# A change to a kernel

A Trainium2 kernel in Tile. Each change is traced through the code before it is run; then its result is given, and at the end why.

## The inputs

From the reference program:

~~~python
D_MODEL = 1024
BATCH = 1
SEQ = 256
DEPTH = 2
N_MIXERS = 2
N_POOL_LAYERS = (DEPTH + 1) // 2
N_DN_LAYERS = DEPTH // 2
RMS_EPS = 1e-6
POOL_WINDOWS = (2, 4, 8, 16)
POOL_GROUPS = len(POOL_WINDOWS)
POOL_GROUP_DIM = D_MODEL // POOL_GROUPS
DN_HEAD_DIM = 128
DN_HEADS = D_MODEL // DN_HEAD_DIM
DN_KEY_DIM = DN_HEADS * DN_HEAD_DIM
DN_CONV = 4
DN_CHUNK = 64
DN_IN_DIM = 4 * DN_KEY_DIM + 2 * DN_HEADS
DENSE_FF = 2816
N_EXPERTS = 8
TOP_K = 2
EXPERT_FF = 3584
kernel_name = "hybrid_pool_gdn_moe_trunk"
_drawn_inputs = setup_inputs
def setup_inputs(seed: int = 0) -> dict:
    key = jax.random.key(seed)
    ks = jax.random.split(key, 24)
    f32 = jnp.float32
    D = D_MODEL
    NP, ND = N_POOL_LAYERS, N_DN_LAYERS
    def nrm(k, shape, fan_in):
        return jax.random.normal(k, shape, f32) * (fan_in ** -0.5)
    def gain(k, shape):
        return 1.0 + 0.05 * jax.random.normal(k, shape, f32)
    dt = jnp.exp(jax.random.uniform(ks[10], (ND, DN_HEADS), f32,
                                    minval=math.log(1e-3), maxval=math.log(1e-1)))
    return {
        "x": jax.random.normal(ks[0], (BATCH, SEQ, D), f32),
        "norm_mix_g": gain(ks[1], (DEPTH, D)),
        "norm_ffn_g": gain(ks[2], (DEPTH, D)),
        "pool_w_in": nrm(ks[3], (NP, D, D), D),
        "pool_w_group": nrm(ks[4], (NP, POOL_GROUPS, POOL_GROUP_DIM, POOL_GROUP_DIM), POOL_GROUP_DIM),
        "pool_scale": gain(ks[5], (NP, D)),
        "dn_w_in": nrm(ks[6], (ND, D, DN_IN_DIM), D),
        "dn_conv_w": nrm(ks[7], (ND, DN_CONV, 3 * DN_KEY_DIM), DN_CONV),
        "dn_a_log": jnp.log(jax.random.uniform(ks[8], (ND, DN_HEADS), f32, minval=1.0, maxval=16.0)),
        "dn_dt_bias": dt + jnp.log(-jnp.expm1(-dt)),
        "dn_norm_g": gain(ks[9], (ND, DN_HEAD_DIM)),
        "dn_w_out": nrm(ks[11], (ND, DN_KEY_DIM, D), DN_KEY_DIM),
        "ffn_w_gate": nrm(ks[12], (NP, D, DENSE_FF), D),
        "ffn_w_up": nrm(ks[13], (NP, D, DENSE_FF), D),
        "ffn_w_down": nrm(ks[14], (NP, DENSE_FF, D), DENSE_FF),
        "moe_router_w": nrm(ks[15], (ND, D, N_EXPERTS), D),
        "moe_router_b": 0.01 * jax.random.normal(ks[16], (ND, N_EXPERTS), f32),
        "moe_w_gate": nrm(ks[17], (ND, N_EXPERTS, D, EXPERT_FF), D),
        "moe_w_up": nrm(ks[18], (ND, N_EXPERTS, D, EXPERT_FF), D),
        "moe_w_down": nrm(ks[19], (ND, N_EXPERTS, EXPERT_FF, D), EXPERT_FF),
        "final_norm_g": gain(ks[20], (D,)),
    }
def setup_inputs(seed=0):
    import zlib
    import numpy as np
    out = dict(_drawn_inputs(seed))
    spreads = {}
    factors = {'moe_router_b': 2.815}
    for name, (base, spread) in spreads.items():
        noise = np.random.default_rng([zlib.crc32(name.encode()), seed]).standard_normal(out[name].shape)
        drawn = base * np.exp(spread * noise) if base else spread * noise
        out[name] = __import__('jax').numpy.asarray(drawn.astype(out[name].dtype))
    for name, factor in factors.items():
        out[name] = (out[name] * factor).astype(out[name].dtype)
    return out
~~~

## The kernel

This version passes the check below. Parts that the changes do not touch are left out, as marked.

~~~python
from contextlib import ExitStack
import numpy as np
import concourse.bass as bass
import concourse.tile as tile
from concourse import mybir
from concourse._compat import with_exitstack
F32 = mybir.dt.float32
F32R = mybir.dt.float32r
I32 = mybir.dt.int32
AF = mybir.ActivationFunctionType
ALU = mybir.AluOpType
AX = mybir.AxisListType
PSUM = bass.MemoryType.PSUM
P = 128
D = 1024
T = 256
KC = D // P
H = 8
DFF = 2816
NE = 8
EFF = 3584
NCH = EFF // 512
EPS = 1e-6
UNIT = 2048
# ... lines 25 to 27 left out
wd w0 wd*3 d1 d0*4 co w0 d1 w0 n0 d1 n0*6 d1 w1 w0 w1*2 co w2 w1 n0*4 n1*4 w1 n0 n1 n0 w3 m0 m1*2 n1 w0 w4 n1*2
m0 w5 n1*5 m1 m0 w2*2 m0 w2*2 m1 w3 co w3*2 m2*4 c0b c1b g w3 w4*4 m3 c2a w6 w7 c2b g*2 w8 m3*3 c2b m4 c2a*2 c2b
# ... lines 30 to 34 left out
m10 c10b*2 c9a*2 m11 s0 c8a qk0 s0 s1 w14 qk0 c10b w12 s1 w12*2 m11 w13 w15 w16 w12 s1 w17 m11 s0*2 q0 w18 m12*3
s1*2 w13 wm00 kd0 c10a*2 w13 w14 wm10 qk0 wm00 wm10 s1 w13 c11b s1*2 q0 m12 q0 um00 w14 m13 c10a q0 c10b w14
um00 w14 c11a s1*2 c11b q0 um10*2 kd0 r0*2 c11a*2 q0 c10a c11b m13 qk0 s1*2 c12a m13 r0*3 m13 r0 c12a r0*2 s1*2
w15*2 r0 o00 v2 m14 w15 c0a r0 c12a v2 c12b c12a r0 w19 m14 r0 o00 s1 o00 m14 c11b c12b*2 c11a v3 m14 r0*2 s1
wm01 c13a r0 c13a*2 v3 um01 w16*2 w15 wm11 kd1 c13b q0 wm11 c13b wm01 c12b kd1 o00*2 w16 um01 m15*2 r0 um11 o00
c13a um11 c13b*2 c15a r1*2 o00*2 o10 r1 m15 r0 o10 c14a q1 o00 r1*3 w16 o10*3 qk1 r1*2 qk1*2 o10 r1*2 q1*2 qk1
m15 r1*4 w17*4 o01 q1*2 o10 r1 q1 o01 o10 y00 o01 y00 y10 r1 c14b r1 c15b o11 o10 y01 q1 o01*2 y01 y11 o11*2 w18
o01*2 o11 w18*3 o01 y11 o01 w19 f o11*2 y10 y20 o11 w19*3 y20 y30*2 o11*2 f*3 cl0 f y21*2
# ... lines 43 to 48 stand in the diff
BACC = {"dynamic_dma_scratch_size": 1024}
def _constants():
    t = np.arange(P)
    loc, ch = t % 64, t // 64
    i64 = np.arange(64)
    same = (ch[:, None] == ch[None, :]).astype(np.float32)
    sw = (t + 64) % P
    cols = [
# ... lines 57 to 59 left out
        ("half0", np.repeat((ch == 0)[:, None], P, 1)),
        ("half1", np.repeat((ch == 1)[:, None], P, 1)),
        ("same", same),
        ("tri64", loc[:, None] <= i64[None, :]),
        ("far64", np.where(loc[:, None] <= i64[None, :], 0.0, -1e30)),
    ]
    i16 = np.arange(16)
    cols += [
        ("eye16", (loc % 16)[:, None] == i16[None, :]),
        ("up16", (loc[:, None] // 16 == i64[None, :] // 16) & (loc[:, None] < i64[None, :])),
        ("mask16", (loc // 16)[:, None] == np.arange(4)[None, :]),
    ]
    for b in (16, 32):
        i, j = loc[:, None], i64[None, :]
        m = (i // (2 * b) == j // (2 * b)) & ((i // b) % 2 == 1) & ((j // b) % 2 == 0)
        cols.append((f"lev{b}", m))
    cols += [
        ("before", t[:, None] < t[None, :]),
        ("iota", np.repeat(t[None, :] + 1, P, 0)),
        ("erev", np.repeat((NE - np.arange(NE))[None, :], P, 0)),
        ("row", t[:, None] + 1 + np.array([0, P, 2 * T])[None, :]),
    ]
    at, parts = {}, []
    n = 0
    for name, a in cols:
        a = np.asarray(a, np.float32)
        at[name] = (n, a.shape[1])
        n += a.shape[1]
        parts.append(a)
    return at, np.ascontiguousarray(np.concatenate(parts, 1))
def _windows():
    t, s = np.arange(T)[None, :], np.arange(T)[:, None]
    parts = []
    for w in (2, 4, 8, 16):
        a = np.where((t >= s) & (t - s < w), 1.0 / np.minimum(t + 1, w), 0.0) - (t == s)
        parts += [a[:P], a[P:, P:]]
    return np.ascontiguousarray(np.concatenate(parts, 1), np.float32)
# ... lines 97 to 106 left out
U_WIN, U_GRP, U_FFN, U_DN, U_OUT = 0, 4, 5, 5 + 33, 5 + 33 + 16
NPRE = U_OUT + 4
UPE = 42
def _layout(inp):
# ... lines 111 to 125 left out
    moe = np.empty((NE, UPE, P, UNIT), np.float32)
    for k, name in ((0, "moe_w_gate"), (2, "moe_w_up")):
        w = f(name)[0].reshape(NE, 2, 4, P, NCH, 512).transpose(0, 4, 1, 3, 2, 5)
        w = w.reshape(NE, NCH, 2, P, UNIT)
        for c in range(NCH):
            at = c * 4 + (max(c - 1, 0)) * 2 + k
            moe[:, at:at + 2] = w[:, c]
    w = f("moe_w_down")[0].reshape(NE, 14, 2, P, D).transpose(0, 1, 3, 2, 4).reshape(NE, 14, P, UNIT)
    for c in range(NCH):
        at = (c + 2) * 4 + c * 2 if c < NCH - 1 else NCH * 4 + (NCH - 1) * 2
        moe[:, at:at + 2] = w[:, 2 * c:2 * c + 2]
    prm = np.empty((P, PRM_W), np.float32)
    def put(name, a):
# ... lines 139 to 146 left out
    bc = np.stack([f("norm_mix_g")[0], f("norm_ffn_g")[0], f("norm_mix_g")[1], f("norm_ffn_g")[1],
# ... lines 148 to 153 left out
class Lane:
    def __init__(self, tc, eng, held):
        self.tc, self.eng, self.held, self.last = tc, eng, held, None
    def __getattr__(self, name):
# ... lines 158 to 160 left out
        def call(*a, **k):
            r = f(*a, **k)
            if self.held["on"]:
                self.tc.keep_in_program_order(r)
                if self.last is not None:
                    self.tc.add_manual_dep(r.ins, self.last, mybir.DependencyInfo(
# ... lines 167 to 171 left out
def trunk(ctx: ExitStack, tc, x, gcol, win, prm, bc, cst, eye, pre, moe, out):
    nc = tc.nc
    held = {"on": False}
    pe, act, dve, pool, sp = [Lane(tc, e, held) for e in (nc.tensor, nc.scalar, nc.vector, nc.gpsimd, nc.sync)]
    cp = ctx.enter_context(tc.tile_pool(name="cp", reuse_waits="tile", bufs=1))
    wp = ctx.enter_context(tc.tile_pool(name="wp", reuse_waits="tile", bufs=1))
    edge = ctx.enter_context(tc.tile_pool(name="edge", reuse_waits="tile", bufs=1, side="right"))
    dve.memset(edge.tile([P, 120], F32, name="edge"), 0.0)
    excr = ExitStack()
    cr = excr.enter_context(tc.tile_pool(name="cr", reuse_waits="tile", bufs=1, side="right"))
    store = ctx.enter_context(tc.tile_pool(name="store", bufs=1, space=bass.MemoryType.DRAM))
    kept_rows = store.tile([2 * T + 1 + P, D], F32, name="rows")
# ... lines 184 to 191 left out
    HQ = [slice(0, 512), slice(512, 1024)]
    TT = [slice(tt * P, (tt + 1) * P) for tt in range(2)]
# ... lines 194 to 196 left out
    ident = [idt]
# ... lines 198 to 200 left out
    for tt in range(2):
# ... lines 202 to 207 left out
    idr = cp.tile([P, P], F32R, name="idr")
    ber = cr.tile([P, P], F32R, name="ber")
    onr = cr.tile([P, P], F32R, name="onr")
    iota = cp.tile([P, P + NE], F32, name="iota")
    rb = cp.tile([P, NE], F32, name="rb")
    def C(name):
        if name == "ident":
            return ident[0]
        o, n = CAT[name]
        return ct[:, o:o + n]
# ... lines 218 to 222 left out
    econ = cp.tile([P, 8], F32, name="econ")
    dve.memset(econ, float(np.e))
    ring = {"n": 0, "pools": None}
    def half(raw, s, lo_eng=None, hp=None, name=("whi", "wlo"), bufs=4):
        hi, lo = [(hp or wp).tile([P, 1024], F32R, name=n_, bufs=bufs) for n_ in name]
        split(hi, lo, raw[:, s * 1024:(s + 1) * 1024], lo_eng)
        return hi, lo
    def raw_tile(dtype=F32):
        return wp.tile([P, UNIT], dtype, name="raw", bufs=RAWS["r"])
    def load(src, i, dma=1):
        k = "r"
        if ring["pools"] is not None:
            k = RING[ring["n"] % len(RING)]
            ring["n"] += 1
        if k == "r":
            raw = raw_tile()
        else:
            ring[k] = (ring.get(k, -1) + 1) % RAWS[k]
            raw = ring["pools"][k].tile([P, UNIT], F32, name=f"raw_{k}{ring[k]}")
        n = UNIT // dma
        for d in range(dma):
            sp.dma_start(raw[:, d * n:(d + 1) * n], src[i, :, d * n:(d + 1) * n])
        return raw
    def unit(src, i, dma=1, lo_engs=(None, None)):
        raw = load(src, i, dma)
        return [half(raw, s, lo_engs[s]) for s in range(2)]
    def split(dst_hi, dst_lo, src, lo_eng=None):
        hi = act.copy(dst_hi, src)
        lo = (lo_eng or dve).tensor_tensor(dst_lo, src, dst_hi.bitcast(F32), op=ALU.subtract)
        return hi, lo
    def flat(a):
        return a.rearrange("p a b -> p (a b)")
    def rstd(dst, ss, scale, n=1):
# ... lines 256 to 269 left out
    def ws_cols(o, parts, c, xh, xl):
        for kc in range(KC):
            hi, lo = parts[kc // 4]
# ... lines 273 to 278 left out
    np_ = es.enter_context(tc.tile_pool(name="np", reuse_waits="tile", bufs=1))
    eso, exr, esf = ExitStack(), ExitStack(), ExitStack()
    xr = exr.enter_context(tc.tile_pool(name="xr", reuse_waits="tile", bufs=1, side="right"))
    late = [xr.tile([P, 2, 2, T], F32R, name="XX0")]
    szA = xr.tile([P, 2, 4, P], F32, name="szA")
    late.append(xr.tile([P, 2, 2, T], F32R, name="XX1"))
    fm = esf.enter_context(tc.tile_pool(name="fm", reuse_waits="tile", bufs=1))
# ... lines 286 to 289 left out
    def hidden(f, gu, dst):
        sg = fm.tile([P, T], F32, name="sg", bufs=2)
        dve.tensor_mul(sg, gu[:, 0, :], rrow)
        act.activation(sg, sg, AF.Silu)
        hm = fm.tile([P, T], F32, name="hm", bufs=2)
# ... lines 295 to 297 left out
    with tc.tile_pool(name="pps", reuse_waits="tile", bufs=1, space=PSUM) as ps, \
            tc.tile_pool(name="pm", reuse_waits="tile", bufs=1) as pm:
# ... lines 300 to 313 left out
            return ps.tile([P, 2, 256], F32, name="tp", bufs=2)
# ... lines 315 to 327 left out
        def project(g):
            pus[g] = (b_tp if g == 0 else b_yq)()
            for s in range(2):
                for tt in range(2):
                    for kc in range(4 * s, 4 * s + 4):
                        o, first, last = pus[g][:, tt, :], kc == tt == 0, kc == KC - 1 and tt == 1
# ... lines 334 to 336 left out
                        hi, lo = wparts[g][s]
# ... lines 338 to 352 left out
        def group_mm(g):
# ... lines 354 to 356 left out
            hi, lo = gparts[g // 2]
# ... lines 358 to 363 left out
        def cols(g):
# ... lines 365 to 385 left out
        def first_gu(g, fs=(0, 1)):
            for f in fs:
                for i in range(2):
                    for kc in (2 * g, 2 * g + 1):
                        hi, lo = fparts[i, kc // 4]
# ... lines 391 to 395 left out
        for tt in range(2):
            for kc in range(KC):
                pe.transpose(txs[kc // 2][:, kc % 2, TT[tt]], h[:, tt, kc * P:(kc + 1) * P], C("ident"))
        for kc in range(KC):
# ... lines 400 to 406 left out
        for tt in range(2):
# ... lines 408 to 461 left out
        for tt in range(2):
            norm_scale(stf[tt], 4)
        for tt in range(2):
# ... lines 465 to 476 left out
    with esf:
        held["on"] = False
        ya = [[ps.tile([P, 512], F32, name="ya", bufs=4) for q in range(2)] for tt in range(2)]
        def down_mm(parts, mids, f, tt, st, sp):
            hh, hl = mids[f]
            hi, lo = parts[f]
# ... lines 483 to 488 left out
        def down(j, mids, first):
            parts = unit(pre, U_FFN + 3 * j + 2)
            for f in range(2):
                for tt in range(2):
                    down_mm(parts, mids, f, tt, first and f == 0, False)
# ... lines 494 to 511 left out
        pg, pu_ = [unit(pre, U_FFN + 30 + k) for k in range(2)]
# ... lines 513 to 529 left out
        return de.tile(shape, F32, name="t4", bufs=2)
# ... lines 531 to 539 left out
    WQ = dn.tile([P, H, 2, 256], F32, name="WQ")
# ... lines 541 to 568 left out
    G = [slice(0, 4), slice(4, 8)]
# ... lines 570 to 572 left out
        return ps.tile(shape, F32, name="ya", bufs=4)
    def bank_b(shape):
        return ps.tile(shape, F32, name="gu", bufs=4)
# ... lines 576 to 588 left out
        small(n_) for n_ in ("rk", "rq", "rqs", "rr", "cb", "rke", "dd", "ik", "so", "ro")]
# ... lines 590 to 600 left out
        dve.tensor_copy(iota, ct[:, CAT["iota"][0]:CAT["iota"][0] + P + NE])
# ... lines 602 to 604 left out
        ident[0] = idr.bitcast(F32)
        act.copy(ber, C("before"))
        dve.tensor_scalar(onr, C("ident"), 0.0, 1.0, op0=ALU.mult, op1=ALU.add)
# ... lines 608 to 614 left out
    def weights_in(key, raw, engs):
# ... lines 616 to 619 left out
        for s in range(2):
            hi, lo = [wp.tile([P, 1024], F32R, name=n_, bufs=4) for n_ in ("whi", "wlo")]
# ... lines 622 to 627 left out
    first = []
# ... lines 629 to 673 left out
    def project(n):
        which, j = order[n]
        pj[n] = bank_b([P, 2, T])
        if which == 3:
            for tt in range(2):
                for s in range(2):
                    hi, lo = parts[n][s]
# ... lines 681 to 686 left out
        for c in range(2):
            for s in range(2):
# ... lines 689 to 694 left out
                hi, lo = parts[n][s]
# ... lines 696 to 707 left out
    def conv(n, c):
# ... lines 709 to 723 left out
        dst = (WQ[:, hd_, :, 64:192], kT[:, hd_, :], vts.get(hd_))[which]
# ... lines 725 to 728 left out
        for tt in range(2):
# ... lines 730 to 733 left out
        for tt in range(2):
# ... lines 735 to 737 left out
    def gates():
        pbT = bank([P, T])
        for kc in range(KC):
# ... lines 741 to 747 left out
        for tt in range(2):
# ... lines 749 to 755 left out
        zn, ez, dz, tz, t2, lu, sp_ = [small(n_) for n_ in ("zn", "ez", "dz", "tz", "t2", "lu", "sp")]
# ... lines 757 to 769 left out
        dve.scalar_tensor_tensor(sp_, za, 0.0, lu, op0=ALU.max, op1=ALU.add)
# ... lines 771 to 800 left out
    def k_nat(g, tt):
        tp = bank([P, 4, P])
# ... lines 803 to 826 left out
    def solve(g):
        s = G[g]
        pk = bank4()
        for tt in range(2):
            kk_rows(g, pk, tt, lambda h_, t_, c: kT[:, h_, t_ * P + c * 64:t_ * P + c * 64 + 64])
            yield
        at = XT()[:, :, s]
# ... lines 834 to 841 left out
        for tt in range(2):
# ... lines 843 to 854 left out
        for tt in range(2):
# ... lines 856 to 882 left out
    def w_mat(g, tt):
        pw = bank([P, 4, P])
# ... lines 885 to 887 left out
        dst = WQ[:, G[g], tt, :].rearrange("p a (c b) -> p a c b", c=4)[:, :, 0:4:3, :]
# ... lines 889 to 891 left out
        for tt in range(2):
# ... lines 893 to 902 left out
    def q_nat(g):
        for tt in range(2):
            tp = bank([P, 4, P])
# ... lines 906 to 920 left out
        for tt in range(2):
# ... lines 922 to 930 left out
        tt, c = divmod(n, 2)
# ... lines 932 to 964 left out
    def chunk_out(tt, g):
# ... lines 966 to 992 left out
        tp = bank_b([P, 4, P])
# ... lines 994 to 1000 left out
        for o_h, _, t in sides:
# ... lines 1002 to 1007 left out
    def mix_out(j, tt):
        if (0, tt) not in yo:
            for q in range(2):
                yo[q, tt] = bank([P, 512])
        for f in range(2):
            kc = 2 * j + f
            hi, lo = parts[16 + j][f]
# ... lines 1015 to 1031 left out
    sts2 = [stat(2) for _ in range(2)]
    gens = {"f": first_in(), "co": consts(), "g": gates(), "cl0": close_mixer(0), "wd": weights_in("d10", raws[1], (dve, dve))}
    for tt in range(2):
# ... lines 1035 to 1052 left out
    steps = [name for name, _, n in (w.partition("*") for w in DN_ORDER.split()) for _ in range(int(n or 1))]
    for name in steps:
        next(gens[name], None)
    xst = [[xrow(tt, q) for q in range(2)] for tt in range(2)]
    assert all(next(g_, "end") == "end" for g_ in gens.values())
    sts = sts2
    es.close()
    ring["pools"]["s"] = ctx.enter_context(tc.tile_pool(name="wp2", reuse_waits="tile", bufs=1))
    raw = load(moe, 1)
    second = [half(raw, 0)]
    second.append([wp.tile([P, 1024], F32R, name=n_, bufs=4) for n_ in ("whi", "wlo")])
    act.copy(second[1][0], raw[:, 1024:])
    for q in range(2):
        dve.tensor_add(h[:, 1, HQ[q]], h[:, 1, HQ[q]], yo[q, 1])
    dve.tensor_tensor(second[1][1], raw[:, 1024:], second[1][0].bitcast(F32), op=ALU.subtract)
    eso.close()
    mp = ctx.enter_context(tc.tile_pool(name="mp", reuse_waits="tile", bufs=1))
# ... lines 1070 to 1076 stand in the diff
        return mps.tile(list(shape), F32, name="gu", bufs=4)
    def xg_tiles(i):
        return [mp.tile([P, 4, 256], F32R, name=f"{n_}{i}", bufs=1) for n_ in ("xgh", "xgl")]
    def half_mm(o, x_, s, hf, part, at, n, qs=(0, 1)):
        (xh_, xl_), (hi, lo) = x_[hf], part
        for q in qs:
            k, a = (at % 2) * 2 + q, slice(q * 512, q * 512 + 512)
            mm3(o, xh_[:, k, s], xl_[:, k, s], hi[:, a], lo[:, a], at == q == 0, at == n - 1 and q == 1)
    def sm(name, n=8):
        return mp.tile([P, 2, n], F32, name=name)
    hT = [xg_tiles(i) for i in range(2)]
# ... lines 1088 to 1099 stand in the diff
        for k in range(4):
            pe.transpose(tp[:, k, :], xst[tt][q][:, k * P:(k + 1) * P], C("ident"))
        return tp
    def cols_split(tt, q, tp):
        split(hT[q][0][:, :, TT[tt]], hT[q][1][:, :, TT[tt]], tp)
    def logits():
        plT = ms_bank([P, T])
        for kc in range(KC):
            a = slice(KC * 16 + kc * 8, KC * 16 + kc * 8 + P)
            xh_, xl_ = hT[kc // 4]
            mm3(plT, pth[:, a], ptl[:, a], xh_[:, kc % 4, :], xl_[:, kc % 4, :], kc == 0, kc == KC - 1)
        return plT
    def top1(l, m, oh_):
        dve.tensor_reduce(m, l, axis=AX.X, op=ALU.max)
        e1 = mp.tile([P, 2, 8], F32, name="e1", bufs=1)
        for tt in range(2):
            dve.scalar_tensor_tensor(e1[:, tt], l[:, tt], m[:, tt], er[:, tt], op0=ALU.is_equal, op1=ALU.mult)
        s1 = mp.tile([P, 2, 1], F32, name="s1", bufs=1)
        dve.tensor_reduce(s1, e1, axis=AX.X, op=ALU.max)
        dve.tensor_tensor(oh_, er, s1.to_broadcast([P, 2, 8]), op=ALU.is_equal)
    def pick(plT):
# ... lines 1121 to 1123 left out
        plg = ms_bank([P, 2, 32])
        for tt in range(2):
            pe.transpose(plg[:, tt, :], lT[0:32, TT[tt]], C("ident")[0:32, 0:32])
        dve.tensor_add(lg, plg[:, :, 0:8], rb[:, None, :].to_broadcast([P, 2, 8]))
        top1(lg, m1, o1)
        dve.scalar_tensor_tensor(l2, o1, -3.0e38, lg, op0=ALU.mult, op1=ALU.add)
        top1(l2, m2, o2)
        dve.tensor_add(mk, o1, o2)
# ... lines 1132 to 1150 stand in the diff
            dve.scalar_tensor_tensor(tid[:, tt], o2[:, tt], float(T), econ[:, 1 + tt:2 + tt].to_broadcast([P, 8]), op0=ALU.mult,
                                     op1=ALU.add)
        dve.tensor_scalar(den, ed, 1.0, None, op0=ALU.add)
        dve.reciprocal(w1, den)
        dve.tensor_mul(w2, w1, ed)
# ... lines 1156 to 1201 stand in the diff
        state["kept", k] = r
    def gain(k, tt):
# ... lines 1204 to 1225 stand in the diff
    def gate_pick():
# ... lines 1227 to 1247 stand in the diff
        state[e, "out", q] = t
        split(*t, yps[e][q])
    def scatter(e, tt, q):
        po = (gu_bank if e == NE - 1 else ms_bank)([P, 512])
        for i, t in enumerate(state[e, "out", q]):
            pe.matmul(po, sel[e][:, tt, :], t, start=i == 0, stop=i == 1)
        hs = h[:, tt, HQ[q]]
        dve.scalar_tensor_tensor(hs, po, gate[:, tt, e:e + 1], hs, op0=ALU.mult, op1=ALU.add)
        if e == NE - 1:
            act.activation(row_tile(), hs, AF.Square, accum_out=st_out[tt][:, q:q + 1])
            if tt == 0:
                if q == 0:
                    state["hg"] = raw_tile()
                pool.tensor_tensor(state["hg"][:, HQ[q]], hs, state["g"][:, HQ[q]], op=ALU.mult)
    def close(g):
        rows_ = raw_tile().rearrange("p (t q n) -> p t q n", t=2, q=2)
        for tt in range(2):
            norm_scale(st_out[tt], 2)
        for tt in range(2):
            for q in range(2):
                r = rows_[:, tt, q]
                if tt == 0:
                    act.activation(r, state["hg"][:, HQ[q]], AF.Copy, scale=st_out[0][:, 5:6])
# ... lines 1271 to 1277 stand in the diff
        def gate_up(e, c):
            at = len(jobs)
            dense = e == c == block == 0
            for i in range(4 if dense else 0, 8):
                w_, hf, s = i // 4, i // 2 % 2, i % 2
# ... lines 1283 to 1301 stand in the diff
                    if c == fc == 0:
                        yps[e] = [mps.tile([P, 512], F32, name=f"y{q}") for q in range(2)]
                    st, sp_ = c == 0 and fc == 0, c == NCH - 1 and fc == 3
                    if final and fc == 3:
# ... lines 1306 to 1312 stand in the diff
                        after(at + (3, 5)[q], put, e, q)
                    elif not final:
                        after(at + (3, 5)[q], out_split, e, q)
                        for tt in range(2):
                            after(at + (5, 7)[q], scatter, e, tt, q)
                if final:
                    for q in range(2):
                        for tt in range(2):
                            after(at + 3, scatter, e, tt, q)
# ... lines 1322 to 1342 stand in the diff
                        after(at + 8 + 2 * tt, gain, c - 3, tt)
# ... lines 1344 to 1389 stand in the diff
            act.activation(xst[1][q], h[:, 1, HQ[q]], AF.Square, accum_out=sts[1][:, q:q + 1])
            if q == 0:
                cols_split(0, 0, tps[0])
        norm_scale(sts[1], 2)
        cols_split(0, 1, tps[1])
        for q in range(2):
            norm_row(xst[1][q], 1, q, sts[1], gbc[3])
        pg = [gu_bank() for _ in range(2)]
        state["first"] = [[None, None], [None, None]]
        def mm(hf, s, tt, part, qs=(0, 1)):
            half_mm(pg[tt], hT, TT[tt], hf, part, 2 * hf + s, 4, qs)
        def gate_rows(tt):
            act.activation(pg[tt], pg[tt], AF.Silu)
            t = [row_tile(F32R) for _ in range(2)] if tt else [a.rearrange("p a b -> p (a b)") for a in pair()]
            state["first"][0][tt], state["first"][1][tt] = t
            split(*t, pg[tt])
        class Later:
            def tensor_tensor(self, *a, **k):
                self.run = lambda: dve.tensor_tensor(*a, **k)
        later = Later()
        def rows_split(tt):
            for q in range(2):
                split(hh[:, tt, HQ[q]], hl[:, tt, HQ[q]], xst[tt][q])
        for s in range(2):
            mm(0, s, 0, first[s])
# ... lines 1415 to 1417 left out
        mm(1, 0, 0, second[0])
        rows_split(1)
        ahead(0)
        pk = pick(logits())
        next(pk)
        mm(0, 0, 1, first[0], (0,))
        next(pk)
# ... lines 1425 to 1452 stand in the diff
        post.setdefault(2, []).append(gate_pick)
        post.setdefault(8, []).append(weights)
# ... lines 1455 to 1463 stand in the diff
    arrays = _layout(inputs)
    nc = bacc.Bacc("TRN2", target_bir_lowering=False, num_devices=1, **BACC)
    feed, args = {}, []
    for name, shape in SHAPES.items():
        a = np.ascontiguousarray(arrays[name])
        feed[f"in_{name}"] = a
        args.append(nc.dram_tensor(f"in_{name}", shape, F32, kind="ExternalInput").ap())
    o = nc.dram_tensor("out_0", (T, D), F32, kind="ExternalOutput").ap()
# ... lines 1472 to 1474 left out
    return r.results[0]["out_0"].reshape(1, T, D)
~~~

## The check

Each version is built for the chip and then run in the instruction-level simulator with its race detector on. The run must end, and the outputs must be finite and agree with the reference within bounds. A version can fail by a data race, a semaphore race, a deadlock, NaN or inf, wrong values, a read of memory that it has not written, or a refusal by the build. The simulator fills memory that was never written with NaN and refuses most reads of bytes that still belong to an earlier tile. Tile gives a tile its slot at its first write; tiles of one tag take their slots in the order in which the code first writes them, while other ready work may be reordered; a deadlock over slots is found when the kernel is built.

## Change 1, to the kernel above

~~~diff
--- before.py
+++ after.py
@@ -43,6 +43,7 @@
 cl0*6 y31*2
 """
 TURN = 4
+FEW, SLIM = 4, 64
 SWAP = 9
 RAWS = {"r": 6, "s": 9, "t": 1}
 RING = "rsrrssrsssrsssrt"
@@ -1070,7 +1071,7 @@
     mps = ctx.enter_context(tc.tile_pool(name="mps", reuse_waits="tile", bufs=1, space=PSUM))
     st_out = [stat(2) for _ in range(2)]
     TT = [slice(tt * P, (tt + 1) * P) for tt in range(2)]
-    state, sel, xg, yps = {}, {}, {}, {}
+    state, sel, xg, yps, cols = {}, {}, {}, {}, {}
     def ms_bank(shape):
         return mps.tile(shape, F32, name="ms", bufs=2)
     def gu_bank(shape=(P, 512)):
@@ -1088,12 +1089,14 @@
     hh = mp.tile([P, 2, D], F32R, name="hnh")
     hl = mp.tile([P, 2, D], F32R, name="hnl")
     er = iota[:, None, P:].to_broadcast([P, 2, 8])
-    m1, m2, ed, den, w1, w2 = [sm(n_, 1) for n_ in ("m1", "m2", "ed", "den", "w1", "w2")]
+    six = mp.tile([P, 6, 2, 1], F32, name="six")
+    m1, m2, ed, den, w1, w2 = [six[:, i] for i in range(6)]
     lg, o1, o2, l2, gate, g2, rf = [sm(n_) for n_ in ("lg", "o1", "o2", "l2", "gate", "g2", "rf")]
     mk = mp.tile([P, 2, 8], F32R, name="mk")
     cmi = mp.tile([P, 16], I32, name="cmi")
     slot = cmi[:, 8:]
-    cmi = cmi[:, :1]
+    fit, cmi = cmi[:, 1:2], cmi[:, :1]
+    first_unit = mp.tile([P, 32], I32, name="unit")
     tid = mp.tile([P, 2, 8], F32R, name="tid")
     def cols_T(tt, q):
         tp = gu_bank((P, 4, P))
@@ -1132,19 +1135,48 @@
         dve.tensor_sub(ed, m2, m1)
         yield
     def ranks():
+        pn = ms_bank([P, 8])
+        for tt in range(2):
+            pe.matmul(pn, onr, mk[:, tt, :], start=tt == 0, stop=tt == 1)
         prk = ms_bank([P, 2, 8])
         pe.matmul(prk[:, 0, :], ber, mk[:, 0, :], start=True, stop=True)
         pe.matmul(prk[:, 1, :], ber, mk[:, 1, :], start=True, stop=False)
         pe.matmul(prk[:, 1, :], onr, mk[:, 0, :], start=False, stop=True)
+        b, at = raw_tile(), [0]
+        def part(shape):
+            n = int(np.prod(shape))
+            at[0] += n
+            a = b[:, at[0] - n:at[0]]
+            return a if len(shape) == 1 else a.rearrange("p (a b) -> p a b", a=shape[0])
+        cnt, key, place = part((8,)), part((8,)), part((8,))
+        ge, put_ = part((8, 8)), part((8, 8))
+        dve.memset(key[:, 0:1], 1.0e6)
+        dve.scalar_tensor_tensor(key[:, 1:], pn[:, 1:], float(NE), iota[:, P + 1:], op0=ALU.mult, op1=ALU.add)
+        dve.tensor_tensor(ge, key[:, None, :].to_broadcast([P, 8, 8]), key[:, :, None].to_broadcast([P, 8, 8]), op=ALU.is_ge)
+        dve.tensor_reduce(place, ge, axis=AX.X, op=ALU.add)
+        dve.tensor_tensor(put_, place[:, None, :].to_broadcast([P, 8, 8]), iota[:, :8, None].to_broadcast([P, 8, 8]), op=ALU.is_equal)
+        def sorted_(dst):
+            big = b[:, 768:896].rearrange("p (t a b) -> p t a b", t=2, a=8)
+            for tt in range(2):
+                dve.tensor_tensor(big[:, tt], put_, dst[:, tt, None, :].to_broadcast([P, 8, 8]), op=ALU.mult)
+            dve.tensor_reduce(dst, big, axis=AX.X, op=ALU.add)
         dve.scalar_tensor_tensor(rf, prk, 1.0, mk.bitcast(F32), op0=ALU.add, op1=ALU.mult)
-        pn = ms_bank([P, 8])
-        for tt in range(2):
-            pe.matmul(pn, onr, mk[:, tt, :], start=tt == 0, stop=tt == 1)
-        return pn
-    def most(pn):
-        cmx = mp.tile([P, 1], F32, name="cmx")
-        dve.tensor_reduce(cmx, pn, axis=AX.X, op=ALU.max)
-        dve.tensor_copy(cmi, cmx)
+        sorted_(rf)
+        yield
+        big = b[:, 896:960].rearrange("p (a b) -> p a b", a=8)
+        top, some, unit_ = part((1,)), part((8,)), part((8,))
+        dve.tensor_copy(cnt, pn)
+        dve.tensor_reduce(top, cnt, axis=AX.X, op=ALU.max)
+        dve.tensor_copy(cmi, top)
+        dve.tensor_tensor(big, put_, cnt[:, None, :].to_broadcast([P, 8, 8]), op=ALU.mult)
+        dve.tensor_reduce(some, big, axis=AX.X, op=ALU.add)
+        dve.scalar_tensor_tensor(fit, some[:, NE - FEW:NE - FEW + 1], float(P // SLIM), top, op0=ALU.mult, op1=ALU.max)
+        dve.tensor_tensor(big, put_, iota[:, None, P:].to_broadcast([P, 8, 8]), op=ALU.mult)
+        dve.tensor_reduce(unit_, big, axis=AX.X, op=ALU.add)
+        dve.tensor_scalar(first_unit[:, :8], unit_, -float(UPE), float(NE * UPE), op0=ALU.mult, op1=ALU.add)
+        for a in (o1, o2):
+            sorted_(a)
+        yield
     def weights():
         pool.tensor_tensor(ed, econ[:, 0:1, None].to_broadcast([P, 2, 1]), ed, op=ALU.pow)
         for tt in range(2):
@@ -1156,46 +1188,58 @@
         dve.tensor_mul(gate, o1, w1.to_broadcast([P, 2, 8]))
         dve.tensor_mul(g2, o2, w2.to_broadcast([P, 2, 8]))
         dve.tensor_add(gate, gate, g2)
-    def choose(pr_):
-        Sp = state["mp"].tile([P, 2, 2, P], F32R, name="Sp", bufs=1)
-        for tt in range(2):
-            for k in range(2):
-                dve.tensor_scalar(Sp[:, tt, k, :], iota[:, :P], rf[:, tt, 2 * pr_ + k:2 * pr_ + k + 1], None,
-                                  op0=ALU.is_equal)
-        state["Sp", pr_] = Sp
-        for k in range(2):
-            xg[2 * pr_ + k] = [None, None]
-    def gather(pr_, kc, lo_eng=None, bank_=None):
+    def width(e):
+        return state["width"].get(e, P)
+    def choose(es_):
+        Sp = state["mp"].tile([P, 2, 2, P], F32R, name="Sp", bufs=1).rearrange("p t a b -> p t (a b)")
+        n = T // len(es_)
+        for tt in range(2):
+            for k, e in enumerate(es_):
+                dve.tensor_scalar(Sp[:, tt, k * n:(k + 1) * n], iota[:, :n], rf[:, tt, e:e + 1], None, op0=ALU.is_equal)
+        for k, e in enumerate(es_):
+            state["Sp", e] = Sp
+            xg[e] = [None, None]
+            cols[e] = slice(k * n, (k + 1) * n)
+            state["width"][e] = n
+    def gather(es_, kc, lo_eng=None, bank_=None):
         if kc % 4 == 0:
             t = xg_tiles(kc // 4)
-            for k in range(2):
-                xg[2 * pr_ + k][kc // 4] = t
+            for e in es_:
+                xg[e][kc // 4] = t
         pg = (bank_ or ms_bank)([P, 2, 256])
         for i, src in enumerate((hh, hl)):
             for tt in range(2):
                 pe.matmul(pg[:, i, :], src[:, tt, kc * P:(kc + 1) * P],
-                          state["Sp", pr_][:, tt].rearrange("p a b -> p (a b)"), start=tt == 0, stop=tt == 1)
+                          state["Sp", es_[0]][:, tt], start=tt == 0, stop=tt == 1)
         for i in range(2):
-            (dve.tensor_copy if i and lo_eng else act.copy)(xg[2 * pr_][kc // 4][i][:, kc % 4, :], pg[:, i, :])
+            (dve.tensor_copy if i and lo_eng else act.copy)(xg[es_[0]][kc // 4][i][:, kc % 4, :], pg[:, i, :])
     def back(e):
         pst = ms_bank([P, 2, P])
-        for tt in range(2):
-            pe.matmul(pst[:, tt, :], state["Sp", e // 2][:, tt, e % 2, :], idr, start=True, stop=True)
+        n = width(e)
+        for tt in range(2):
+            for k in range(P // n):
+                pe.matmul(pst[k * n:(k + 1) * n, tt, :], state["Sp", e][:, tt, cols[e]], idr, start=True, stop=True)
         sel[e] = state["mp"].tile([P, 2, P], F32R, name="ST", bufs=2)
         act.copy(sel[e], pst)
     def where(e):
-        pw = ms_bank([P, 8])
-        for tt in range(2):
-            pe.matmul(pw, state["Sp", e // 2][:, tt, e % 2, :], tid[:, tt, :], start=tt == 0, stop=tt == 1)
-        spare = econ[:, 6:7]
-        dve.scalar_tensor_tensor(spare, pw[:, e:e + 1], 0.0, econ[:, 3:4], op0=ALU.is_equal, op1=ALU.mult)
-        dve.tensor_tensor(slot[:, e:e + 1], spare, pw[:, e:e + 1], op=ALU.add)
+        n = width(e)
+        pw = ms_bank([P, 8])[:n]
+        for tt in range(2):
+            pe.matmul(pw, state["Sp", e][:, tt, cols[e]], tid[:, tt, :], start=tt == 0, stop=tt == 1)
+        spare = econ[:n, 6:7]
+        dve.scalar_tensor_tensor(spare, pw[:, e:e + 1], 0.0, econ[:n, 3:4], op0=ALU.is_equal, op1=ALU.mult)
+        dve.tensor_tensor(slot[:n, e:e + 1], spare, pw[:, e:e + 1], op=ALU.add)
     def put(e, q):
         if q == 0:
             state["put"] = state["rows"].tile([P, D], F32, name="rows", bufs=2)
-        act.copy(state["put"][:, HQ[q]], yps[e][q])
+        n, r, y = width(e), state["put"], yps[e][q]
+        if n == P:
+            act.copy(r[:, HQ[q]], y)
+        else:
+            act.copy(r[:n, HQ[q]], y[n:2 * n])
+            dve.tensor_add(r[:n, HQ[q]], r[:n, HQ[q]], y[:n])
         if q == 1:
-            pool.indirect_dma_start(kept_rows, bass.IndirectOffsetOnAxis(ap=slot[:, e:e + 1], axis=0), state["put"], None)
+            pool.indirect_dma_start(kept_rows, bass.IndirectOffsetOnAxis(ap=slot[:n, e:e + 1], axis=0), r[:n], None)
     def fetch(k):
         r = raw_tile().rearrange("p (t n) -> p t n", t=2)
         sp.dma_start(r, kept_rows[1 + k * T:1 + (k + 1) * T, :].rearrange("(t p) n -> p t n", t=2))
@@ -1204,22 +1248,27 @@
         dve.scalar_tensor_tensor(h[:, tt], state["kept", k][:, tt], (w1, w2)[k][:, tt], h[:, tt], op0=ALU.mult, op1=ALU.add)
     def row_tile(dtype=F32):
         return state["tmp"].tile([P, 512], dtype, name="hm", bufs=2)
-    def opened(pg):
+    def opened(pg, n=P):
         hm = row_tile()
-        act.activation(hm, pg, AF.Silu)
+        act.activation(hm[:n], pg[:n], AF.Silu)
         return hm
-    def gated(hm, pu_):
-        dve.tensor_mul(hm, hm, pu_)
+    def gated(hm, pu_, n=P):
+        dve.tensor_mul(hm[:n], hm[:n], pu_[:n])
         return hm
     def pair(spare=False):
         if spare:
             t = raw_tile(F32R).rearrange("p (i a b) -> p i a b", i=4, a=4)
             return t[:, 0], t[:, 1]
         return [state["tmp"].tile([P, 4, P], F32R, name=n_, bufs=1) for n_ in ("th", "tl")]
-    def hidden_T(hm, spare):
+    def hidden_T(hm, spare, n=P):
         tp = gu_bank((P, 4, P))
         for k in range(4):
-            pe.transpose(tp[:, k, :], hm[:, k * P:(k + 1) * P], C("ident"))
+            pe.transpose(tp[:, k, :n], hm[:n, k * P:(k + 1) * P], C("ident")[:n, :n])
+        if n < P:
+            state["side"] = 1 - state.get("side", 0)
+            th = pair(True)[0] if spare else state["tmp"].tile([P, 4, P], F32R, name=("th", "tl")[state["side"]], bufs=1)
+            split(th[:, :, :n], th[:, :, n:], tp[:, :, :n])
+            return th, None
         th, tl = pair(spare)
         split(th, tl, tp)
         return th, tl
@@ -1227,21 +1276,23 @@
         ps_ = ms_bank([P, 512])
         for i in range(2):
             for tt in range(2):
-                pe.matmul(ps_, state["Sp", 0][:, tt, 0, :], state["first"][i][tt], start=i == tt == 0, stop=i == tt == 1)
+                pe.matmul(ps_, state["Sp", 0][:, tt, cols[0]], state["first"][i][tt], start=i == tt == 0, stop=i == tt == 1)
         state["sg"] = row_tile()
         act.copy(state["sg"], ps_)
     def last_mm(e, c, part):
         y, (th, tl), (hi, lo) = yps[e], state["hid", e, c], part
         for q in range(2):
             for a, b in ((th, hi), (tl, hi), (th, lo)):
+                if a is None:
+                    continue
                 pe.matmul(y[q], a[:, 3, :], b[:, HQ[q]], start=False, stop=b is lo)
             out_split(e, q, True)
     def down_mm(e, c, fc, part, qs, st, sp_):
         y, (th, tl), (hi, lo) = yps[e], state["hid", e, c], part
         for q in qs:
             pe.matmul(y[q], th[:, fc, :], hi[:, HQ[q]], start=st, stop=False)
-            pe.matmul(y[q], th[:, fc, :], lo[:, HQ[q]], start=False, stop=False)
-        for q in qs:
+            pe.matmul(y[q], th[:, fc, :], lo[:, HQ[q]], start=False, stop=sp_ and tl is None)
+        for q in qs if tl is not None else ():
             pe.matmul(y[q], tl[:, fc, :], hi[:, HQ[q]], start=False, stop=sp_)
     def out_split(e, q, spare=False):
         t = [a.rearrange("p a b -> p (a b)") for a in pair(spare)]
@@ -1271,7 +1322,7 @@
                 else:
                     norm_row(r, tt, q, st_out[tt], g)
                 (nc.scalar if q else nc.sync).dma_start(out[tt * P:(tt + 1) * P, HQ[q]], r)
-    def expert_steps(block):
+    def expert_steps(block, few=0):
         jobs, post = [], {}
         def after(i, f, *a):
             post.setdefault(i, []).append(lambda: f(*a))
@@ -1283,19 +1334,19 @@
                 def mm(part, w_=w_, hf=hf, s=s):
                     if hf == s == 0:
                         state[e, w_] = gu_bank()
-                    half_mm(state[e, w_], xg[e], TT[e % 2], hf, part, 2 * hf + s, 4)
-                jobs.append((e * UPE + c * 4 + max(c - 1, 0) * 2 + 2 * w_ + hf, s, mm))
+                    half_mm(state[e, w_][:width(e)], xg[e], cols[e], hf, part, 2 * hf + s, 4)
+                jobs.append(((e, c * 4 + max(c - 1, 0) * 2 + 2 * w_ + hf), s, mm))
             def opening_():
-                state["sg"] = opened(state[e, 0])
+                state["sg"] = opened(state[e, 0], width(e))
             def hidden():
-                state["hm", e, c] = gated(state.pop("sg"), state[e, 1])
+                state["hm", e, c] = gated(state.pop("sg"), state[e, 1], width(e))
             if not dense:
                 after(at + 4, opening_)
             after(len(jobs) - 1, hidden)
             return at
         def down(e, c):
             at = len(jobs)
-            base = e * UPE + ((c + 2) * 4 + c * 2 if c < NCH - 1 else NCH * 4 + (NCH - 1) * 2)
+            base = (c + 2) * 4 + c * 2 if c < NCH - 1 else NCH * 4 + (NCH - 1) * 2
             final = e == NE - 1 and c == NCH - 1
             for fc in range(4):
                 def mm(part, fc=fc):
@@ -1306,7 +1357,7 @@
                         last_mm(e, c, part)
                     else:
                         down_mm(e, c, fc, part, (0, 1), st, sp_)
-                jobs.append((base + fc // 2, fc % 2, mm))
+                jobs.append(((e, base + fc // 2), fc % 2, mm))
             if c == NCH - 1:
                 for q in range(2):
                     if not final and not block:
@@ -1322,21 +1373,24 @@
                     after(at + 3, lambda: close(state["g"]))
             return at
         def turn(e, c):
-            state["hid", e, c] = hidden_T(state.pop(("hm", e, c)), (e, c) == (NE - 1, NCH - 1))
+            state["hid", e, c] = hidden_T(state.pop(("hm", e, c)), (e, c) == (NE - 1, NCH - 1), width(e))
         prev = None
         for e in range(NE):
             for c in range(NCH):
+                if (e, c) == (1, 0):
+                    cut = len(jobs)
                 at = gate_up(e, c)
                 if prev is not None:
                     after(at + (3 if c != 1 or e == 0 else TURN), turn, *prev)
                     down(*prev)
-                if e % 2 == 1 and c == NCH - 1 and e < NE - 1:
-                    after(at + 4, choose, (e + 1) // 2)
+                if e % 2 == 1 and c == NCH - 1 and e < NE - 1 - (few and 2):
+                    es_ = range(e + 1, NE if few and e + 1 == NE - few else e + 3)
+                    after(at + 4, choose, es_)
                     for k, kc in zip((6, 7, 8, 9, 9, 10, 11, 11), range(KC)):
-                        after(at + k, gather, (e + 1) // 2, kc)
-                    for k in range(2):
-                        stays = block or e + 1 + k == NE - 1
-                        after(at + 13 + 16 * k, back if stays else where, e + 1 + k)
+                        after(at + k, gather, es_, kc)
+                    for k, e_ in enumerate(es_):
+                        stays = block or e_ == NE - 1
+                        after(at + 13 + 16 * k, back if stays else where, e_)
                 if e == NE - 1 and not block and c in (3, 4):
                     after(at + 2, fetch, c - 3)
                     for tt in range(2):
@@ -1344,46 +1398,80 @@
                 prev = e, c
         after(len(jobs) - 3, turn, *prev)
         down(*prev)
-        return jobs, post
+        return jobs, post, cut
+    def fresh():
+        for lane in (pe, act, dve, pool, sp):
+            lane.last = None
     def moe_pass(block):
-        jobs, post = expert_steps(block)
-        parts_, loads, n = {}, {}, [0]
+        parts_, loads, n, units = {}, {}, [0], {}
         def take(u, s, lo_eng=None):
+            e, i = u
             if s == 0:
-                loads[u] = load(moe, u, 2 if u == NE * UPE - 1 else 1)
+                if e and e not in units:
+                    units[e] = nc.sync.value_load(first_unit[0:1, e:e + 1], min_val=0, max_val=(NE - 1) * UPE)
+                loads[u] = load(moe, units[e] + i if e else i, 2 if u == (NE - 1, UPE - 1) else 1)
             return half(loads[u], s, lo_eng)
         def ahead(k, lo_eng=None):
-            while n[0] <= min(k, len(jobs) - 1):
-                u, s, _ = jobs[n[0]]
+            while n[0] <= min(k, len(steps_[0]) - 1):
+                u, s, _ = steps_[0][n[0]]
                 parts_[n[0]] = take(u, s, lo_eng)
                 n[0] += 1
-        if block == 0:
-            opening(take, ahead, post)
-        else:
+        def run(start, stop):
+            jobs, post, _ = steps_
+            for i in range(start, stop):
+                last = i >= len(jobs) - SWAP
+                if i == len(jobs) - 5:
+                    state["g"] = raw_tile()[:, :D]
+                    sp.dma_start(state["g"], bc[4:5, :].to_broadcast([P, D]))
+                if (block or i > 1) and not last:
+                    ahead(i + 3)
+                jobs[i][2](parts_.pop(i))
+                for f in post.pop(i, ()):
+                    f()
+                if last:
+                    ahead(i + 3)
+            if stop == len(jobs):
+                for i in sorted(post):
+                    for f in post[i] if i >= start else ():
+                        f()
+        state["width"] = {}
+        steps_ = expert_steps(block)
+        if block:
             dve.tensor_scalar(rf, rf, -float(P), None, op0=ALU.add)
-            choose(0)
+            choose(range(2))
             for kc in range(KC):
-                gather(0, kc)
+                gather(range(2), kc)
             for k in range(2):
                 back(k)
-        for i, (_, _, mm) in enumerate(jobs):
-            last = i >= len(jobs) - SWAP
-            if i == len(jobs) - 5:
-                state["g"] = raw_tile()[:, :D]
-                sp.dma_start(state["g"], bc[4:5, :].to_broadcast([P, D]))
-            if (block or i > 1) and not last:
-                ahead(i + 3)
-            if i == len(jobs) - 20 and block == 0:
-                tc.mark_branch_hint_location("rest", "LikelyTaken", [mybir.EngineType.PE, mybir.EngineType.DVE,
-                    mybir.EngineType.Activation, mybir.EngineType.SP, mybir.EngineType.Pool])
-            mm(parts_.pop(i))
-            for f in post.pop(i, ()):
-                f()
-            if last:
-                ahead(i + 3)
-        for i in sorted(post):
-            for f in post[i]:
-                f()
+            return run(0, len(steps_[0]))
+        opening(take, ahead, steps_[1])
+        cut = steps_[2]
+        run(0, cut)
+        every = [state, sel, xg, yps, cols, parts_, loads, units, ring]
+        saved = [{k: (list(v) if isinstance(v, list) and d is xg else dict(v) if k == "width" else v) for k, v in d.items()}
+                 for d in every]
+        at = n[0]
+        fv = nc.values_load(fit[0:1, 0:1], min_val=0, max_val=2 * T)
+        with tc.If(fv <= P) as arm:
+            fresh()
+            units.clear()
+            steps_ = expert_steps(block, FEW)
+            run(cut, len(steps_[0]))
+        with arm.Else():
+            for d, d_ in zip(every, saved):
+                d.clear()
+                d.update(d_)
+            fresh()
+            units.clear()
+            n[0] = at
+            steps_ = expert_steps(block)
+            run(cut, len(steps_[0]))
+            rv = nc.values_load(cmi[0:1, 0:1], min_val=0, max_val=T)
+            with tc.If(rv > P):
+                fresh()
+                moe_pass(1)
+            fresh()
+        fresh()
     def opening(take, ahead, post):
         tps = [cols_T(0, q) for q in range(2)]
         for q in range(2):
@@ -1425,28 +1513,29 @@
         mm(0, 0, 1, first[0], (1,))
         mm(0, 1, 1, first[1])
         mm(1, 1, 0, second[1])
-        pn = ranks()
+        rk_ = ranks()
+        next(rk_)
         exr.close()
         excr.close()
         state["tmp"] = ctx.enter_context(tc.tile_pool(name="tmp", reuse_waits="tile", bufs=1, side="right"))
         ring["pools"]["t"] = ctx.enter_context(tc.tile_pool(name="wp3", reuse_waits="tile", bufs=1, side="right"))
         state["rows"] = ctx.enter_context(tc.tile_pool(name="wp4", reuse_waits="tile", bufs=1, side="right"))
         state["mp"] = ctx.enter_context(tc.tile_pool(name="mp2", reuse_waits="tile", bufs=1))
-        choose(0)
-        most(pn)
+        choose(range(2))
         ahead(1)
+        next(rk_)
         gate_rows(0)
         for s in range(2):
             mm(1, s, 1, second[s])
         ahead(2, pool)
         ahead(3, later)
         for kc in range(4):
-            gather(0, kc, dve, gu_bank if kc > 1 else None)
+            gather(range(2), kc, dve, gu_bank if kc > 1 else None)
         later.run()
         gate_rows(1)
         def more(kc, job):
             for k in range(2):
-                gather(0, kc + k, dve, gu_bank if kc == 6 else None)
+                gather(range(2), kc + k, dve, gu_bank if kc == 6 else None)
             ahead(job)
         post.setdefault(0, []).append(lambda: more(4, 4))
         post.setdefault(1, []).append(lambda: more(6, 5))
@@ -1455,9 +1544,6 @@
         for k in range(2):
             post.setdefault(9 + k, []).append(lambda k=k: where(k))
     moe_pass(0)
-    rv = nc.values_load(cmi[0:1, 0:1], min_val=0, max_val=T)
-    with tc.If(rv > P, label="rest"):
-        moe_pass(1)
 def kernel(**inputs):
     import concourse.bacc as bacc
     from concourse.bass_utils import run_bass_kernel_spmd
~~~

### Trace

1. The diff, hunk by hunk.
- Adds `FEW, SLIM = 4, 64` and the dict `cols`.
- Packs `m1..w2` into one tile `six`. Adds `fit` (int column 1 of `cmi`) and `first_unit` [P,32] I32.
- `ranks` becomes a generator: PSUM tag `ms` order is now `pn`, `prk`, with scratch in one `raw` tile. It sorts `rf`, then `o1`, `o2`.
- `choose` and `gather` take expert lists; `back`, `where` and `put` work at the expert's width.
- `hidden_T`, `down_mm` and `last_mm` get a form with `tl` None.
- Jobs carry keys (e, i), and weight units come from a register. `moe_pass` splits at `cut` into an If arm and an Else arm; the old tail If moves inside Else.

2. `six`: `six[:, i]` is [P,2,1], the shape `sm(n_, 1)` gave. Each part is written under its own name in `pick` or `weights` before use. In `fit, cmi = cmi[:, 1:2], cmi[:, :1]` the right side is evaluated first, so `fit` is column 1 and `slot` keeps columns 8 to 15. No overlap.

3. Sort. `key[:, 0:1]` = 1e6. The others are 8·count + (7..1), at most 8·256+7 = 2055 and all distinct. `ge[a,b] = key_b >= key_a`, so `place` is 1 for expert 0 and 2..8 for the rest by falling count. `put_[a,b]` is place_b == a+1, since `iota` starts at 1. `sorted_` multiplies along b and reduces X, giving [P,2,8]; a permutation of floats is exact. Scratch: 8+8+8+64+64 = 152 columns, then 1+8+8 to 169; `big` sits at 768:896 and 896:960. Every part is written before it is read. `pn` is the only PSUM input of its VectorE instruction, which is legal.

4. Does anything read an unsorted array against a sorted one? `rf` is formed with unsorted `mk`, then sorted. `o1`, `o2` are sorted at the second `next(rk_)`, while `weights`, which builds `gate`, runs at post 8 and `where` at posts 9 and 10. Both see sorted columns. `unit_` is 8−b, so `first_unit` is 336−42(8−b) = 42b; the largest is 294, matching `max_val`, and 294+41 = 335 is the last unit. Expert 0 stays in place 0, as the constant index for e = 0 requires.

5. `ms` has two slots: `pn` and `prk`. `prk` is last read by the `rf` line, `pn` by `tensor_copy(cnt, pn)`. Between them `choose` and `ahead(1)` take no `ms` tile; the gathers follow. No circular wait there. The scratch `b` takes one of six `raw` slots, and `ahead(1)` loads little before its last read. Some holders are in omitted lines, so that total cannot be formed.

6. Fit: `some[4]`·2 max `top`, at most 512, equal to `max_val`. `fit <= 128` gives top ≤ 128 and fifth count ≤ 64, so places 4 to 7 all fit 64 slots. A block above 128 goes to Else, where `rv > P` still runs `moe_pass(1)`.

7. Steps: expert 0 has 4 + 6·8 + 6·4 = 76 jobs, so `cut` = 76. Posts added by `opening` end at index 10, so none is lost when `steps_` is rebuilt. At cut `ahead` has reached job 78. Job 79 has s = 1 and uses `loads[u]` kept in the dict. Both arms start from n = 79. Posts below `start` are skipped, later ones are recreated.

8. Few arm: at e = 1, `es_` = (2,3); at e = 3, 4 == NE−4 gives (4..7); e = 5 is excluded by `e < 5`. n = 256//4 = 64, so `Sp` and `xg` are exactly filled. Gather kc 0 comes at at+6, after the last read of half 0 at at+5. `where` for 4, 5, 6 falls at at+13, 29, 45 and `back(7)` at at+61, each before its `put` or `scatter`.

9. Slim arithmetic: `hm[:64]` is transposed into `tp[:, k, :64]` with a 64×64 identity. `split` puts hi in columns 0:64 and lo in 64:128 of one tile. The product with `hi` then `lo` gives rows 0:64 = hi part and 64:128 = lo part. `put` copies `y[64:128]` to `r[:64]` and adds `y[:64]`. Every row of y is written; stop falls on the lo product when `tl` is None, and `last_mm` skips None. For expert 7, `sel` repeats the selection in both halves, so `scatter` sums both. Values agree.

10. `back` writes `pst[64:128]` with an F32R matmul of 64 columns. Is the start legal? The Trainium skill's TensorE page allows column tiles at output partition 0/32/64/96. Its PSUM page says float32r forces col_grp=0xf in the encoding, yet the bits follow the quadrants written. Each product here is a complete single group, so no bit of another open sum matters. Whether the builder objects to F32R at partition 64 no printed line shows. `act.copy` from partitions 64.. to 0.. has one input; `tensor_add` has one SBUF and one PSUM input, so no two-quadrant SBUF pair.

11. Partial tiles: `slot[:n]`, `r[:n]`, `pw[:n]` and `econ[:n]` are read over exactly the written rows. The lanes' `last` is cleared by `fresh()` on entry to each arm and after.

12. Tiles live across the branch: `yps[0]`, three whi/wlo pairs, `xg` are read in both arms. Could the If arm wait for a release that needs an Else reader? `y0` has one slot, and expert 1 in the If arm needs it after `put(0)`, while Else also reads `yps[0]`. If releases were counted across both arms, the build would find a cycle; if each arm accounts for itself, none exists. The Python dicts, including `ring`, are restored to the state at cut, so each arm repeats the same sequence. The skill does not say how slots behave between arms, and the printed lines do not decide it.

13. Registers: `units.clear()` in each arm makes SP reload its values there, so no value born in one arm is used in the other.

14. Forecast: no wrong value, unwritten read or unordered access was found. The riskiest access is expert 1's `y0`/`y1` in the If arm, against the readers restored by `d.update(d_)` in Else; a slot deadlock is the leading alternative, a build refusal of the F32R product at partition 64 the next. On the printed lines the version is expected to pass, with moderate doubt.

Verdict before the run: it passes the check (chance of passing: 62 in 100).

### Result

The version deadlocked.

~~~text
DeadlockException: Deadlock detected!
Tile raw_s5_5955 (needed by I-5956, InstDMACopy from kernel.py::163) is waiting for a slot of tag 'raw_s5' (without tag= or offset=, a tile's tag is its name) of pool 'wp2' (bufs=1); all of that tag's slots are held by raw_s5_5530.
Tile whi_5797 (needed by I-5799, InstTensorCopy from kernel.py::163) is waiting for a slot of tag 'whi' (without tag= or offset=, a tile's tag is its name) of pool 'wp' (bufs=4); all of that tag's slots are held by whi_5510, whi_5520, whi_5532, whi_5787.
Tile y0_5824 (needed by I-5826, InstMatmult from kernel.py::163) is waiting for a slot of tag 'y0' (without tag= or offset=, a tile's tag is its name) of pool 'mps' (bufs=1); all of that tag's slots are held by y0_4761.
If the tiles on a line above must be live at the same time, raise bufs= for their tag or give some of them another tag.
  line 1558, in kernel: with tile.TileContext(nc, schedule_with_timeline_sim=True) as tc:
~~~

## Trying a fix

Step 12 found this as its alternative: tiles open at `cut` are also read in Else, so the If arm cannot reuse their slots. `y0_4761` fits `yps[0]`; `whi_5510`, `whi_5520`, `whi_5532` fit the three prefetched halves; `raw_s5_5530` fits their weight unit.

~~~diff
--- before.py
+++ after.py
@@ -1323,5 +1323,5 @@
                     norm_row(r, tt, q, st_out[tt], g)
                 (nc.scalar if q else nc.sync).dma_start(out[tt * P:(tt + 1) * P, HQ[q]], r)
-    def expert_steps(block, few=0):
+    def expert_steps(block, es=range(NE), few=False):
         jobs, post = [], {}
         def after(i, f, *a):
@@ -1376,14 +1376,12 @@
             state["hid", e, c] = hidden_T(state.pop(("hm", e, c)), (e, c) == (NE - 1, NCH - 1), width(e))
         prev = None
-        for e in range(NE):
+        for e in es:
             for c in range(NCH):
-                if (e, c) == (1, 0):
-                    cut = len(jobs)
                 at = gate_up(e, c)
                 if prev is not None:
                     after(at + (3 if c != 1 or e == 0 else TURN), turn, *prev)
                     down(*prev)
-                if e % 2 == 1 and c == NCH - 1 and e < NE - 1 - (few and 2):
-                    es_ = range(e + 1, NE if few and e + 1 == NE - few else e + 3)
+                if e % 2 == 1 and c == NCH - 1 and e + 1 in es and not few:
+                    es_ = range(e + 1, e + 3)
                     after(at + 4, choose, es_)
                     for k, kc in zip((6, 7, 8, 9, 9, 10, 11, 11), range(KC)):
@@ -1399,5 +1397,5 @@
         after(len(jobs) - 3, turn, *prev)
         down(*prev)
-        return jobs, post, cut
+        return jobs, post
     def fresh():
         for lane in (pe, act, dve, pool, sp):
@@ -1417,12 +1415,13 @@
                 parts_[n[0]] = take(u, s, lo_eng)
                 n[0] += 1
-        def run(start, stop):
-            jobs, post, _ = steps_
-            for i in range(start, stop):
-                last = i >= len(jobs) - SWAP
-                if i == len(jobs) - 5:
+        def run():
+            jobs, post = steps_
+            head, final = jobs[0][0][0], jobs[-1][0][0] == NE - 1
+            for i in range(len(jobs)):
+                last = final and i >= len(jobs) - SWAP
+                if final and i == len(jobs) - 5:
                     state["g"] = raw_tile()[:, :D]
                     sp.dma_start(state["g"], bc[4:5, :].to_broadcast([P, D]))
-                if (block or i > 1) and not last:
+                if (block or head or i > 1) and not last:
                     ahead(i + 3)
                 jobs[i][2](parts_.pop(i))
@@ -1431,40 +1430,38 @@
                 if last:
                     ahead(i + 3)
-            if stop == len(jobs):
-                for i in sorted(post):
-                    for f in post[i] if i >= start else ():
-                        f()
+            for i in sorted(post):
+                for f in post[i]:
+                    f()
+        def begin(es_):
+            choose(es_)
+            for kc in range(KC):
+                gather(es_, kc)
+            for e in es_:
+                (back if block or e == NE - 1 else where)(e)
         state["width"] = {}
-        steps_ = expert_steps(block)
         if block:
+            steps_ = expert_steps(block)
             dve.tensor_scalar(rf, rf, -float(P), None, op0=ALU.add)
-            choose(range(2))
-            for kc in range(KC):
-                gather(range(2), kc)
-            for k in range(2):
-                back(k)
-            return run(0, len(steps_[0]))
+            begin(range(2))
+            return run()
+        rest = range(NE - FEW, NE)
+        steps_ = expert_steps(block, range(NE - FEW))
         opening(take, ahead, steps_[1])
-        cut = steps_[2]
-        run(0, cut)
-        every = [state, sel, xg, yps, cols, parts_, loads, units, ring]
-        saved = [{k: (list(v) if isinstance(v, list) and d is xg else dict(v) if k == "width" else v) for k, v in d.items()}
-                 for d in every]
-        at = n[0]
+        run()
         fv = nc.values_load(fit[0:1, 0:1], min_val=0, max_val=2 * T)
         with tc.If(fv <= P) as arm:
             fresh()
             units.clear()
-            steps_ = expert_steps(block, FEW)
-            run(cut, len(steps_[0]))
+            n[0] = 0
+            steps_ = expert_steps(block, rest, True)
+            begin(rest)
+            run()
         with arm.Else():
-            for d, d_ in zip(every, saved):
-                d.clear()
-                d.update(d_)
             fresh()
             units.clear()
-            n[0] = at
-            steps_ = expert_steps(block)
-            run(cut, len(steps_[0]))
+            n[0] = 0
+            steps_ = expert_steps(block, rest)
+            begin(rest[:2])
+            run()
             rv = nc.values_load(cmi[0:1, 0:1], min_val=0, max_val=T)
             with tc.If(rv > P):
~~~

The arms differ only from place 4, so places 0 to 3 now finish before the branch: the last down product, both `put` calls and every loaded unit are consumed. Each arm then makes its own `Sp`, `xg`, weights and `y` tiles, and shares only tiles that are never reallocated. Prefetch still needs four `whi` slots. Remaining risks are the slim F32R product at partition 64 in simulation, register-based loads, and Tile's handling of slots between arms. Chance of passing: 66 in 100.

The patched version was refused by the build.

~~~text
DOES NOT COMPILE: (Matmult: I-8869)Source Kernel "kernel:"File "kernel.py",line 163 [INTERNAL_ERROR] [NCC_IXCG864] ISA check failed
 6# 0x000055719FAB459B in bin/walrus_driver
[cut]
~~~

### A second try, on top of the first

The run shows that the first fault is gone: no slot deadlock is reported, and a second fault that it hid now shows. The back end refuses `Matmult: I-8869` with `NCC_IXCG864`, an ISA check. The message is cut and names only `kernel.py` line 163, the shared `call`, so the place is inferred. In the slim arm `width(7)` is 64, and `back(7)` loops over k in 0 and 1; k = 1 writes `pst[64:128]` from the F32R operands `Sp` and `idr`. The Trainium skill's PSUM page says float32r forces col_grp=0xf, all four column groups, which likely cannot start at column 64. The other printed slim products start at partition 0. The change's loop over `P // n` set this off. One repair is to fill both halves with one product from partition 0.

~~~diff
--- before.py
+++ after.py
@@ -1217,7 +1217,12 @@
         pst = ms_bank([P, 2, P])
         n = width(e)
-        for tt in range(2):
-            for k in range(P // n):
-                pe.matmul(pst[k * n:(k + 1) * n, tt, :], state["Sp", e][:, tt, cols[e]], idr, start=True, stop=True)
+        picks = state["Sp", e][:, :, cols[e]]
+        if n < P:
+            picks = raw_tile(F32R)[:, :2 * P].rearrange("p (t n) -> p t n", t=2)
+            for tt in range(2):
+                for k in range(P // n):
+                    dve.tensor_scalar(picks[:, tt, k * n:(k + 1) * n], iota[:, :n], rf[:, tt, e:e + 1], None, op0=ALU.is_equal)
+        for tt in range(2):
+            pe.matmul(pst[:, tt, :], picks[:, tt, :], idr, start=True, stop=True)
         sel[e] = state["mp"].tile([P, 2, P], F32R, name="ST", bufs=2)
         act.copy(sel[e], pst)
~~~

The doubled selection has 128 columns, so each product writes partitions 0 to 127 as the wide form already does, and both halves of `sel[7]` hold the same 0/1 rows. It borrows one of six `raw` slots before the arm loads any weights, and only two products read it. If I-8869 is another slim product, such as a 64-column F32R one from partition 0, the refusal stays. The simulation has also not yet been reached, so wrong values or races could still appear. Chance of passing: 66 in 100.

The patched version passed the check.

The last run confirms that no slot deadlock and no ISA refusal remain; the patched version was not run on a chip. The patch cures the fault, and width, sorting and both arms stay. It gives up prefetch and overlap between experts 3 and 4, in both arms. Changing `back` removed the refusal. The printed `where` still makes 64-column F32R products from partition 0 in the slim arm, and they build, which points to the product at partition 64; the `col_grp` reading of it stays an inference. In the first try, `raw_s5_5530` fits the unit of the third prefetched half alone, since jobs 76 and 77 share the unit before it.

## Why change 1 failed

By Tile's description a release depends on all accessors of a tile, and an If block is one discrete unit, so a read in Else holds the slot through the If arm. Before the change the one If stood at the tail without an Else. The second fault's rule is likely the skill's float32r `col_grp`; `back` then wrote 128 columns from partition 0.

On a chip. The build stops while the instructions are being ordered, so no program exists and nothing reaches a chip.

The trace in hindsight. Step 12 reached the right place and left it open. It said that a count of releases across both arms would give a cycle, then wrote "the printed lines do not decide it", and step 14 turned that into an expected pass. The release over all accessors, together with `name=f"y{q}"` having one slot, would have decided it. Restoring Python dicts restores names, not slots.

The list in step 12 also left out the raw tile whose second half job 79 takes in both arms, and the `hm` tile of expert 0's last chunk, which `turn` reads in both arms. The count of 76 jobs in step 7 and the reach of `ahead` to 78 are right.

Step 10 quoted the float32r encoding but drew from it only a point about the bits, and left open whether the builder accepts the instruction. The build refused a Matmult once the deadlock was gone, and it passed when `back` no longer wrote its 64-column products. Step 14 had named that product as its next suspect.

To carry over. When a Tile kernel is split into If and Else arms, list every tile made before the branch and accessed in either arm, and check whether an arm needs its slot again, since the release waits for all accessors and the If block is one discrete unit. Prefetched weight parts, raw loads and open accumulators are among the ones to count. Then check each newly narrow product's output partition and dtype, since a deadlock found first can hide a refusal.
